# A change to a kernel

A Trainium2 kernel in Tile. Each change is traced through the code before it is run; then its result is given, and at the end why.

## The inputs

From the reference program:

~~~python
D_MODEL = 1024
BATCH = 1
SEQ = 256
DEPTH = 1
N_MIXERS = 2
D_FF = 4 * D_MODEL
EPS = 1e-6
GLA_HEADS = 4
GLA_DK = D_MODEL // 2
GLA_DV = D_MODEL
GLA_HEAD_K = GLA_DK // GLA_HEADS
GLA_HEAD_V = GLA_DV // GLA_HEADS
GLA_GATE_RANK = 16
GLA_GATE_NORM = 16.0
GLA_CHUNK = 64
GLA_IN = 2 * GLA_DK + 2 * GLA_DV + GLA_GATE_RANK
FOX_HEADS = 16
FOX_HEAD_DIM = D_MODEL // FOX_HEADS
FOX_BLOCK = 128
FOX_IN = 3 * D_MODEL + FOX_HEADS + D_MODEL
DEPTH_2 = 2
GRID_W = 64
CTX_LEN = 256
N_MIXERS_2 = 4
HEAD_DIM = 64
ROPE_THETA = 10000.0
NA_HEADS = 16
NA_WIN_H = 8
NA_WIN_W = 16
GQA_HEADS = 16
GQA_KV_HEADS = 4
SWA_HEADS = 16
SWA_KV_HEADS = 2
SWA_WINDOW = 128
Q_BLOCK = 128
LRU_WIDTH = D_MODEL
LRU_BLOCKS = 16
LRU_BLOCK_DIM = LRU_WIDTH // LRU_BLOCKS
CONV_WIDTH = 4
LRU_C = 8.0
FFN_HIDDEN = ((8 * D_MODEL + 2) // 3 + 255) // 256 * 256
N_MOD = 6
MASK_VALUE = -1e30
N_NA_LAYERS = (DEPTH_2 + 3) // N_MIXERS_2
N_GQA_LAYERS = (DEPTH_2 + 2) // N_MIXERS_2
def setup_inputs(seed=0):
    out = dict(first_inputs(seed))
    for name, value in second_inputs(seed + 1).items():
        if name != "x":
            out[name + "_2"] = value
    return out
def setup_inputs(seed=0):
    import zlib
    import numpy as np
    out = dict(_drawn_inputs(seed))
    spreads = {}
    factors = {'norm_mix_2': 8.0,
     'norm_ffn_2': 6.633,
     'norm_final_2': 2.713,
     'na_rpb_2': 8.0,
     'gqa_q_gain_2': 8.0,
     'gqa_k_gain_2': 8.0}
    for name, (base, spread) in spreads.items():
        noise = np.random.default_rng([zlib.crc32(name.encode()), seed]).standard_normal(out[name].shape)
        drawn = base * np.exp(spread * noise) if base else spread * noise
        out[name] = __import__('jax').numpy.asarray(drawn.astype(out[name].dtype))
    for name, factor in factors.items():
        out[name] = (out[name] * factor).astype(out[name].dtype)
    return out
~~~

## The kernel

This version passes the check below. Parts that the changes do not touch are left out, as marked.

~~~python
from contextlib import ExitStack
import numpy as np
import concourse.bass as bass
import concourse.tile as tile
from concourse import mybir
from concourse._compat import with_exitstack
F32 = mybir.dt.float32
F32R = mybir.dt.float32r
BF16 = mybir.dt.bfloat16
U8 = mybir.dt.uint8
AF = mybir.ActivationFunctionType
ALU = mybir.AluOpType
AX = mybir.AxisListType
P = 128
D = 1024
KD = D // P
S = 256
N2 = 2 * S
NT = S // P
EPS = 1e-6
NEG = -3.0e38
NF = 4096 // P
FH = 2816
NFT = FH // P
HALF = NFT // 2
LEVELS = (1, 2, 4, 8, 16, 32, 64)
C_IDENT, C_TRI, C_COS, C_SIN, C_END = 0, 128, 256, 384, 512
# ... lines 28 to 61 left out
UNITS = _units()
SLOT = {s: i for i, s in enumerate(dict.fromkeys(UNITS))}
@with_exitstack
def net(ctx, tc, x, xt, vecs, gk_w, gk_up, gk_b, g_onorm, wst, final_norm, ctx_in, ctx_t, ada, ada_b, cvec,
        norm_final, rpb, q_gain, k_gain, cmat, cmask, out):
    nc = tc.nc
    V, A, G, T = nc.vector, nc.scalar, nc.gpsimd, nc.tensor
    sb = ctx.enter_context(tc.tile_pool(name="sb", bufs=1))
    ps = ctx.enter_context(tc.tile_pool(name="ps", bufs=1, space=bass.MemoryType.PSUM))
    dr = ctx.enter_context(tc.tile_pool(name="dr", bufs=1, space=bass.MemoryType.DRAM))
    ctr = [0]
    def nm(s):
        ctr[0] += 1
        return f"{s}_{ctr[0]}"
    NT2 = 58
    NW = 12
    def t2(shape, dt=F32):
        return sb.tile([P] + shape, dt, tag="t", bufs=NT2, name=nm("t"))
    def p4(shape, dt=F32):
        return sb.tile([P] + shape, dt, tag="w", bufs=NW, name=nm("p"))
    def col(n=8):
        return sb.tile([P, n], F32, tag="c", bufs=40, name=nm("c"))
    def bank(dt=F32):
        return ps.tile([P, 512], dt, tag="bank", bufs=8, name=nm("b"))
    def const(shape, name, dt=F32):
        return sb.tile(shape, dt, name=name)
# ... lines 88 to 99 left out
    def bcast_row(dst, src, lo, n):
        nc.sync.dma_start(out=dst, in_=bass.AP(tensor=src.tensor, offset=src.offset + lo, ap=[[0, P], [1, n]]))
    raws, convs = {}, {}
    wpos = [0, 0, 0]
    cap = [3]
    def w_load(upto):
        while wpos[0] < min(upto, len(UNITS)):
            raw = sb.tile([P, 1024], F32, tag="raw", bufs=5, name=nm("raw"))
            nc.sync.dma_start(out=raw, in_=wst[SLOT[UNITS[wpos[0]]]])
            raws[wpos[0]] = raw
            wpos[0] += 1
    def w_split(upto):
        while wpos[1] < min(upto, len(UNITS)):
            i = wpos[1]
            raw = raws.pop(i)
            n = 512 if UNITS[i][0] == "h" and UNITS[i][1] == "ffn_out0" and (UNITS[i][2] % HALF) == HALF - 1 else 1024
            h = sb.tile([P, 1024], F32R, tag="w", bufs=NW, name=nm("wh"))
            l = sb.tile([P, 1024], F32R, tag="w", bufs=NW, name=nm("wl"))
            A.copy(out=h[:, :n], in_=raw[:, :n])
            V.tensor_tensor(out=l[:, :n], in0=raw[:, :n], in1=h[:, :n], op=ALU.subtract)
            convs[i] = (h, l)
            wpos[1] += 1
    def wnext(kind):
        i = wpos[2]
        assert UNITS[i][:len(kind)] == kind, (UNITS[i], kind)
        wpos[2] += 1
        w_load(max(i + 1, wpos[1]) + 4)
        w_split(i + 1)
        while wpos[1] < len(UNITS) and wpos[1] - wpos[2] + 1 < cap[0]:
            w_load(wpos[1] + 4)
            w_split(wpos[1] + 1)
        return convs.pop(i)
    def mm3(o, lh, ll, rh, rl, first, last):
        T.matmul(o, lhsT=lh, rhs=rh, start=first, stop=False)
        T.matmul(o, lhsT=ll, rhs=rh, start=False, stop=False)
        T.matmul(o, lhsT=lh, rhs=rl, start=False, stop=last)
    def inv_root(o, ms, n, eps=EPS):
        G.tensor_scalar(out=ms, in0=ms, scalar1=eps, scalar2=None, op0=ALU.add)
        G.tensor_tensor(out=o, in0=ms, in1=mhalf[:, 0:n], op=ALU.pow)
    def root_of(ms):
        V.scalar_tensor_tensor(out=ms[:, 2:3], in0=ms[:, 0:1], scalar=EPS, in1=ms[:, 1:2], op0=ALU.add, op1=ALU.add)
        G.tensor_tensor(out=ms[:, 3:4], in0=ms[:, 2:3], in1=mhalf[:, 0:1], op=ALU.pow)
        return ms[:, 3:4]
    def rstd_of(halves):
        junk = [t2([512]), t2([512])]
        ms = col()
        for hf in range(2):
            A.activation(out=junk[hf], in_=halves[hf], func=AF.Square, scale=1.0 / 32.0,
                         accum_out=ms[:, hf:hf + 1])
        return root_of(ms), junk
    def normed(halves):
        r, xn = rstd_of(halves)
        for hf in range(2):
            V.tensor_scalar(out=xn[hf], in0=halves[hf], scalar1=r, scalar2=None, op0=ALU.mult)
        return xn
    def to_T(*args):
        for _ in to_T_steps(*args):
            pass
    def to_T_steps(xns, dst, t0, scale=None, bias=None):
        n = P * len(xns)
        for k in range(KD):
            pt = bank()
            for i, xn in enumerate(xns):
                T.transpose(out=pt[:, i * P:(i + 1) * P], in_=xn[k // 4][:, (k % 4) * P:(k % 4 + 1) * P],
                            identity=ident)
            h, l = dst[k][0][:, t0:t0 + n], dst[k][1][:, t0:t0 + n]
            if scale is None:
                A.copy(out=h, in_=pt[:, :n])
                V.tensor_tensor(out=l, in0=pt[:, :n], in1=h, op=ALU.subtract)
            elif bias is None:
                A.activation(out=h, in_=pt[:, :n], func=AF.Copy, scale=scale[:, k:k + 1])
                V.scalar_tensor_tensor(out=l, in0=pt[:, :n], scalar=scale[:, k:k + 1], in1=h,
                                       op0=ALU.mult, op1=ALU.subtract)
            else:
                r = t2([n])
                if k % 2:
                    A.activation(out=r, in_=pt[:, :n], func=AF.Identity, scale=scale[:, k:k + 1],
                                 bias=bias[:, k:k + 1])
                else:
                    V.tensor_scalar(out=r, in0=pt[:, :n], scalar1=scale[:, k:k + 1], scalar2=bias[:, k:k + 1],
                                    op0=ALU.mult, op1=ALU.add)
                A.copy(out=h, in_=r)
                V.tensor_tensor(out=l, in0=r, in1=h, op=ALU.subtract)
            yield
    def new_T(n=KD):
        ts_ = [t2([2, S], F32R) for _ in range(n)]
        return [(z[:, 0, :], z[:, 1, :]) for z in ts_]
    def new_T2():
        return [(t2([N2], F32R), t2([N2], F32R)) for _ in range(KD)]
    def xs(X, k, t0, n):
        return X[k][0][:, t0:t0 + n], X[k][1][:, t0:t0 + n]
    def mm_f(o, u, X, k, t0, n, first, last):
        h, l = u
        mm3(o, h[:, k * P:(k + 1) * P], l[:, k * P:(k + 1) * P], *xs(X, k, t0, n), first, last)
    def mm_r(acs, u, xp, t, first, last):
        h, l = u
        for hf in range(2):
            c = slice(hf * 512, (hf + 1) * 512)
            mm3(acs[hf], xp[0][:, t * P:(t + 1) * P], xp[1][:, t * P:(t + 1) * P], h[:, c], l[:, c], first, last)
    def mm_h(o, u, j, xp, t, first, last):
        h, l = u
        c = slice(j * 512, (j + 1) * 512)
        mm3(o, xp[0][:, t * P:(t + 1) * P], xp[1][:, t * P:(t + 1) * P], h[:, c], l[:, c], first, last)
# ... lines 203 to 205 left out
    def mod(L, ci, v):
        assert (L, v) in ready
        return modc[(L, ci, v)]
    site = [0]
    def ada_jobs(jobs):
        steps = [(L, v, both, k) for L, v, both in jobs for k in range(KD)]
        loaded = {}
        def load(n):
            if n < len(steps):
                L, v, _, k = steps[n]
                loaded[n] = sb.tile([P, D], F32, tag="ada", bufs=2, name=nm("a"))
                nc.sync.dma_start(out=loaded[n], in_=ada[(L * 6 + v) * KD + k])
        later = []
        def advance():
            for z in list(later):
                if z[0] < site[0]:
                    z[0] = site[0]
                    if next(z[1], "end") == "end":
                        later.remove(z)
# ... lines 225 to 243 left out
    def ada_finish(L, v, n_c):
# ... lines 245 to 251 left out
        if v in (2, 5):
            yield
            for ci in range(n_c):
                grows[(L, ci, v)] = dr.tile([D], F32, name=nm("row"))
# ... lines 256 to 260 left out
    def load_gates(L, v):
        for ci in range(2):
            for half in range(2):
                if (L, ci, v) in grows:
                    gates[(L, ci, v, half)] = t2([512])
                    bcast_row(gates[(L, ci, v, half)], grows[(L, ci, v)], 512 * half, 512)
    def run(gen, n=1):
        for _ in range(n):
            next(gen, None)
    def ada_run(gen, n=1):
        site[0] += 1
        for _ in range(n):
            f = next(gen, None)
        if f is not None:
            f()
# ... lines 276 to 278 left out
    gkT, gkup, gkbias = t2([S]), t2([512]), t2([512])
    in_order = tc.manual_schedule(engines={mybir.EngineType.SP, mybir.EngineType.Activation, mybir.EngineType.DVE})
    in_order.__enter__()
    for n in range(KD // 2):
        nc.sync.dma_start(out=xraw[n], in_=xt[:, 2 * n:2 * n + 2, :])
# ... lines 284 to 287 left out
        for hf in range(2):
# ... lines 289 to 310 left out
    def later_operands():
        for n in range(2):
            mf = t2([4, P])
            m = min(4, len(LEVELS) - 4 * n)
            nc.sync.dma_start(out=mf[:, 0:m, :], in_=cmask[:, 4 * n:4 * n + m, :])
            G.tensor_copy(out=masks[:, 4 * n:4 * n + m, :], in_=mf[:, 0:m, :])
        bcast_row(gon, g_onorm, 0, 256)
    def conditioning():
        nc.sync.dma_start(out=bcol, in_=ada_b)
        for ci in range(2):
            bcast_row(crow[ci], cvec, ci * D, D)
    rx = [col() for _ in range(NT)]
    def norm_factors():
        for t in range(NT):
            r, _ = rstd_of(xin[t])
            G.tensor_copy(out=rx[t][:, 0:1], in_=r)
            G.tensor_tensor(out=rx[t][:, 1:2], in0=r, in1=r, op=ALU.mult)
            G.tensor_scalar(out=rx[t][:, 2:3], in0=r, scalar1=1.0 / 16.0, scalar2=None, op0=ALU.mult)
    qT, kT, bT = [[t2([2, S]) for _ in range(2)] for _ in range(3)]
    las, zs, es = [], [t2([512]) for _ in range(NT)], [t2([512]) for _ in range(NT)]
    def decay_sums(t):
        pb = bank()
        for h in range(4):
            T.matmul(pb[:, h * P:(h + 1) * P], lhsT=las[t][:, h * P:(h + 1) * P], rhs=tri, start=True, stop=True)
        for h in range(2):
            A.copy(out=bT[h][:, :, t * P:(t + 1) * P],
                   in_=pb[:, h * S:(h + 1) * S].rearrange("p (h t) -> p h t", h=2))
    for f in range(8):
# ... lines 339 to 370 left out
        if f == 5:
            later_operands()
            cap[0] = 5
        if f == 7:
            decay_sums(0)
    in_order.__exit__(None, None, None)
    in_order = tc.manual_schedule(engines={mybir.EngineType.Activation})
    in_order.__enter__()
    AT = [t2([4, P]) for _ in range(NT)]
    ATc = t2([4, P])
    ident4 = ident.rearrange("p (o t) -> p o t", o=1).to_broadcast([P, 4, P])
    def level_diag():
        yield
        for t in range(NT):
            pd = bank()
            sl = slice(t * P, (t + 1) * P)
            for h in range(4):
                T.matmul(pd[:, h * P:(h + 1) * P], lhsT=kT[h // 2][:, h % 2, sl], rhs=qT[h // 2][:, h % 2, sl],
                         start=True, stop=True)
            V.tensor_tensor(out=AT[t], in0=pd.rearrange("p (h t) -> p h t", h=4), in1=ident4, op=ALU.mult)
    def level(li):
# ... lines 392 to 408 left out
        for t in range(NT):
            pl = bank()
            for h in range(4):
                o = (h % 2) * S + t * P
                X = xf[h // 2][1][:, o:o + P]
# ... lines 414 to 435 left out
    def core_step():
        if open_:
            run(open_.pop(0))
        if core:
            open_.append(core.pop(0))
            run(open_[-1])
    vtok = []
    ac = [[bank() for _ in range(2)] for _ in range(NT)]
    for k in range(KD):
        u = wnext(("r", "w_in", k))
        for t in range(NT):
            mm_r(ac[t], u, xT[k], t, k == 0, k == KD - 1)
        if k == 0:
            decay_sums(1)
        if k == 2:
            conditioning()
        if k == 5:
            cap[0] = 3
        core_step()
    for t in range(NT):
        d = [t2([512]) for _ in range(2)]
        for hf in range(2):
# ... lines 458 to 463 left out
    def gate_half(hf, between):
        ac = [bank() for _ in range(NT)]
        for kp in range(4):
            u = wnext(("h", "w_in", 2 * kp, 2048 + 512 * hf))
            for j in range(2):
                k = 2 * kp + j
                for t in range(NT):
                    mm_h(ac[t], u, j, xT[k], t, k == 0, k == KD - 1)
            between(kp)
        for t in range(NT):
# ... lines 474 to 481 left out
        for hf in range(2):
# ... lines 483 to 494 left out
    def gated_heads(t, hf):
        for h in (2 * hf, 2 * hf + 1):
            vs = slice((h % 2) * 256, (h % 2 + 1) * 256)
            V.scalar_tensor_tensor(out=ys[t][hf][:, vs], in0=ost[t][hf][:, vs], scalar=sums[t][1][:, h:h + 1],
                                   in1=sg[t][hf][:, vs], op0=ALU.mult, op1=ALU.mult)
    yT = new_T()
    def heads_T(ks):
        for k in ks:
            pt = bank()
            for t in range(NT):
                T.transpose(out=pt[:, t * P:(t + 1) * P], in_=ys[t][k // 4][:, (k % 4) * P:(k % 4 + 1) * P],
                            identity=ident)
            h, l = yT[k]
            A.copy(out=h, in_=pt[:, :S])
            V.tensor_tensor(out=l, in0=pt[:, :S], in1=h, op=ALU.subtract)
# ... lines 510 to 514 left out
    def second(kp):
        if kp == 0:
            for t in range(NT):
                heads_out(t)
            for t in range(NT):
                gated_heads(t, 0)
        if kp == 2:
            heads_T(range(4))
        if kp in (1, 3):
            ada_run(adaA)
    gate_half(1, second)
    in_order.__exit__(None, None, None)
    def residual(res, ac):
        for hf in range(2):
            V.tensor_tensor(out=res[hf], in0=ac[hf], in1=res[hf], op=ALU.add)
    ac = [[bank() for _ in range(2)] for _ in range(NT)]
    late = []
    for k in range(KD):
# ... lines 533 to 536 left out
        if k < KD - 5:
            for t in range(NT):
                mm_r(ac[t], u, yT[k], t, k == 0, False)
        else:
            late.append((k, u))
    heads_T(range(4, KD))
    hT = new_T()
    for t in range(NT):
        for k, u in late:
            if (t, k) == (1, KD - 1):
                to_T([xin[0]], hT, 0, vc[:, V_FFN0, :])
            mm_r(ac[t], u, yT[k], t, False, k == KD - 1)
        residual(xin[t], ac[t])
    late.clear()
    def tok_up(src, us, finish):
        for t in range(NT):
            o = bank()
            for kp in range(4):
                if t == 0:
                    if kp == 3:
                        to_T([xn[1]], src, P, *finish[1:])
                    us.append(wnext(finish[0]))
                for j in range(2):
                    mm_h(o, us[kp], j, src[2 * kp + j], t, kp + j == 0, kp + j == 4)
            yield t, o
    def tok_T(r, t, zs):
        pt = bank()
        for i in range(len(zs)):
            T.transpose(out=pt[:, i * P:(i + 1) * P], in_=r[:, i * P:(i + 1) * P], identity=ident)
        for i, z in enumerate(zs):
            h, l = [y[:, t * P:(t + 1) * P] for y in z]
            A.copy(out=h, in_=pt[:, i * P:(i + 1) * P])
            V.tensor_tensor(out=l, in0=pt[:, i * P:(i + 1) * P], in1=h, op=ALU.subtract)
# ... lines 570 to 572 left out
    for t, o in tok_up(hT, us, (("h", "ff1"), vc[:, V_FFN0, :])):
# ... lines 574 to 576 left out
        toks.append(r)
    us.clear()
    ac = [[bank() for _ in range(2)] for _ in range(NT)]
    for t in range(NT):
        r, _ = rstd_of(xin[t])
        rr.append(col())
        G.tensor_tensor(out=rr[t][:, 0:1], in0=r, in1=r, op=ALU.mult)
    def ctx_tiles():
        ts_ = []
        for t in range(NT):
            c = [t2([512]) for _ in range(2)]
            for hf in range(2):
                nc.sync.dma_start(out=c[hf], in_=ctx_in[t * P:(t + 1) * P, hf * 512:(hf + 1) * 512])
            ts_.append(c)
        return ts_
# ... lines 592 to 614 left out
    def up1():
        u = wnext(("f", "ff1"))
        pu = bank()
        for k in range(KD):
            mm_f(pu[:, :S], u, hT, k, 0, S, k == 0, k == KD - 1)
        r = t2([S])
        A.activation(out=r, in_=pu[:, :S], func=AF.Relu)
        A.activation(out=r, in_=r, func=AF.Square)
        z = t2([2, S], F32R)
        A.copy(out=z[:, 0, :], in_=r)
        V.tensor_tensor(out=z[:, 1, :], in0=r, in1=z[:, 0, :], op=ALU.subtract)
        return z[:, 0, :], z[:, 1, :]
# ... lines 627 to 631 left out
    def na_bias(head):
        if head < 16:
            biases[head] = t2([NT, S])
            nc.sync.dma_start(out=biases[head], in_=rpb[head])
    for f in range(NF):
# ... lines 637 to 640 left out
        for t in range(NT):
            mm_r(ac[t], u, cur, t, f == 0, f == NF - 1)
        if f < 20:
            ada_run(adaA) if f % 4 != 3 else None
        elif f < 28:
            run(adaA, 8)
            ada_run(adaB) if f % 4 != 3 else None
        if f == 16:
# ... lines 649 to 651 left out
        elif f == 20:
            aT = new_T2()
            ctx_T = ctx_parts(rc, mod(0, 1, 1), mod(0, 1, 0))
            run(ctx_T)
        elif f > 20:
            run(ctx_T)
    na_bias(0)
    na_bias(1)
# ... lines 660 to 662 left out
    for hf in range(2):
        bcast_row(fnb[hf], final_norm, 512 * hf, 512)
    for t in range(NT):
        for hf in range(2):
            V.scalar_tensor_tensor(out=lat[t][hf], in0=ac[t][hf], scalar=rr[t][:, 0:1], in1=lat[t][hf],
                                   op0=ALU.mult, op1=ALU.add)
        r, _ = rstd_of(lat[t])
        for hf in range(2):
# ... lines 671 to 674 left out
    def v_half(hf, tiles, units=None, between=None):
        ac = {t: bank() for t in tiles}
        for kp in range(4):
# ... lines 678 to 682 left out
            for j in range(2):
                k = 2 * kp + j
                for t in tiles:
                    mm_h(ac[t], u, j, aT[k], t, k == 0, k == KD - 1)
            if tiles[0] == 0 or hf == 0 and kp < 3:
                ada_run(adaB)
# ... lines 689 to 807 left out
    def staged(units, fill, done):
        live, after = [], []
        for n in range(len(units) + 8):
            if after and next(after[0], "end") == "end":
                after.pop(0)
                if after:
                    next(after[0], None)
            if n < len(units):
                g = units[n]()
                next(g, None)
                live.append((n, g))
            fill(n)
            keep = []
            for m, g in sorted(live, key=lambda z: -z[0]):
                if m == n or next(g, "end") != "end":
                    keep.append((m, g))
                else:
                    after += done(m)
            live = keep
        assert not live
        for g in after:
            run(g, 9)
    for _ in na_proj(0):
        pass
    order = [(pr, e, kind) for pr in range(KD) for e in range(2) for kind in (2, 0, 1)]
    oc_acc = {}
    def oproj_ctx():
        ac = [bank() for _ in range(2)]
        oc_acc[0] = ac
        for kp in range(4):
            u = wnext(("h", "na_o", 2 * kp, 0))
            for j in range(2):
                k = 2 * kp + j
                while oT[k] is None:
                    yield
                for t in range(2):
                    mm_h(ac[t], u, j, oT[k], 2 + t, k == 0, k == KD - 1)
                    yield
    def chain():
        for pr in range(1, KD):
            yield from na_proj(pr)
        yield from oproj_ctx()
    steps = chain()
    run(steps, 5)
    def fill(n):
        if n < len(order):
            run(steps, (n + 1) * 16 // 6 - n * 16 // 6 if n < 40 else 2)
        if n % 6 == 0:
            ada_run(adaB, 100 if n == 36 else 1)
        if n == 42:
            load_gates(0, 2)
    def done(m):
        pr, r = divmod(m, 6)
        return [na_pv(pr)] if r == 5 else []
    staged([lambda z=z: na_unit(*z) for z in order], fill, done)
    def gated(res, acs, L, ci, v, hf):
        tmp = t2([512])
        V.tensor_tensor(out=tmp, in0=acs, in1=gates[(L, ci, v, hf)], op=ALU.mult)
        V.tensor_tensor(out=res[hf], in0=tmp, in1=res[hf], op=ALU.add)
    hc = ctx_tiles()
    run(steps, 100)
    for t in range(2):
        gated(hc[t], oc_acc[0][t], 0, 1, 2, 0)
    def o_half(hf, t0, res, ci, between=None):
        ac = [bank() for _ in range(2)]
        for kp in range(4):
            if kp == 2 and between is not None:
                between()
            u = wnext(("h", "na_o", 2 * kp, 512 * hf))
            for j in range(2):
                k = 2 * kp + j
                for t in range(2):
                    mm_h(ac[t], u, j, oT[k], t0 + t, k == 0, k == KD - 1)
        for t in range(2):
            gated(res[t], ac[t], 0, ci, 2, hf)
# ... lines 883 to 888 left out
    def ffn_act(pa, pg_, n):
        a = t2([n])
        A.activation(out=a, in_=pa[:, :n], func=AF.Silu)
        V.tensor_tensor(out=a, in0=pg_[:, :n], in1=a, op=ALU.mult)
        if n > S:
            h, l = t2([n], F32R), t2([n], F32R)
        else:
            z = t2([2, n], F32R)
            h, l = z[:, 0, :], z[:, 1, :]
        A.copy(out=h, in_=a)
        V.tensor_tensor(out=l, in0=a, in1=h, op=ALU.subtract)
        return h, l
    def ffn_up(L, src, n):
        ps_ = []
        for _ in range(2):
            u = wnext(("f", f"ffn_in{L}"))
            o = bank()
            for k in range(KD):
                mm_f(o[:, :n], u, src, k, 0, n, k == 0, k == KD - 1)
            ps_.append(o)
        return ffn_act(*ps_, n)
    def ffn_up_first(src):
        us, os_ = [], []
        for _ in range(4):
            us.append(wnext(("f", "ffn_in0")))
            os_.append(bank())
            for k in range(KD):
                mm_f(os_[-1][:, S:N2], us[-1], src, k, S, S, k == 0, k == KD - 1)
        to_T(xn, src, 0, mod(0, 0, 4), mod(0, 0, 3))
        z = []
        for n in range(4):
            for k in range(KD):
                mm_f(os_[n][:, 0:S], us[n], src, k, 0, S, k == 0, k == KD - 1)
            if n % 2:
                z.append(ffn_act(*os_[n - 1:n + 1], N2))
        return z
    def ffn_down0(hf, uu, tiles, between=None):
        ac = {t: bank() for t in tiles}
        for f2 in range(0, HALF, 2):
            u = wnext(("h", "ffn_out0"))
            for j in range(min(2, HALF - f2)):
                f = f2 + j
                for t in tiles:
                    mm_h(ac[t], u, j, uu[f], t, f == 0, f == HALF - 1)
            ada_run(adaC)
            if f2 == 4 and between is not None:
                between()
        for t in tiles:
            gated((lat + hc)[t], ac[t], 0, t // 2, 5, hf)
    gq, gkk = const([P, 64], "gq"), const([P, 64], "gkk")
    bcast_row(gq, q_gain, 0, 64)
    bcast_row(gkk, k_gain, 0, 64)
    cs = t2([2 * P])
    nc.sync.dma_start(out=cs, in_=cmat[:, C_COS:])
    tabs = {}
    for name, g in (("q", gq), ("k", gkk)):
        for t in range(NT):
            cg, sg_ = const([P, 64], f"cg{name}{t}"), const([P, 64], f"sg{name}{t}")
            cos = cs[:, 64 * t:64 * t + 64]
            sin = cs[:, P + 64 * t:P + 64 * t + 64]
            G.tensor_tensor(out=cg, in0=cos, in1=g, op=ALU.mult)
            sv, gv, dv = [z.rearrange("p (a b c) -> p a b c", a=2, b=2) for z in (sin, g, sg_)]
            for b in range(2):
                G.tensor_tensor(out=dv[:, :, b, :], in0=sv[:, :, b, :], in1=gv[:, :, 1 - b, :], op=ALU.mult)
            tabs[(name, t)] = (cg, sg_)
    for part in range(2):
        uu = []
        for f in range(HALF):
            if part == 0 and f < 2:
                uu += ffn_up_first(fT) if f == 0 else []
            else:
                uu.append(ffn_up(0, fT, N2))
            ada_run(adaC, 2)
        if part == 0:
            load_gates(0, 5)
            for hf in range(2):
                ffn_down0(hf, uu, (2, 3, 0, 1))
        else:
            for hf in range(2):
                ffn_down0(hf, uu, (2, 3))
            xn = [normed(t) for t in hc]
            ffn_down0(0, uu, (0, 1))
            bT2 = new_T2()
            ada_run(adaC, 100)
            cap[0] = 7
            ffn_down0(1, uu, (0, 1), lambda: to_T(xn, bT2, S, mod(1, 1, 1), mod(1, 1, 0)))
            xn = [normed(t) for t in lat]
    def bc_h(tab, nh):
        return tab.rearrange("p (o d) -> p o d", o=1).to_broadcast([P, nh, 64])
    def roped(y, nh, tab):
        cg, sg_ = tab
        a, b = t2([nh, 64]), t2([nh, 64])
        V.tensor_tensor(out=a, in0=y, in1=bc_h(cg, nh), op=ALU.mult)
        yield
        yv, bv = [z.rearrange("p h (a b c) -> p h a b c", a=2, b=2) for z in (y, b)]
        sv = sg_.rearrange("p (o a b c) -> p o a b c", o=1, a=2, b=2)
        for bb in range(2):
            V.tensor_tensor(out=bv[:, :, :, bb, :], in0=yv[:, :, :, 1 - bb, :],
                            in1=sv[:, :, :, bb, :].to_broadcast([P, nh, 2, 16]), op=ALU.mult)
        yield
        V.tensor_tensor(out=a, in0=a, in1=b, op=ALU.add)
        return a
    kHs = [t2([N2], F32R) for _ in range(4)]
    kLs = [t2([N2], F32R) for _ in range(4)]
    vg = [None] * 4
    kv_units = []
    def kv_steps(ac):
        for kp in range(4):
            if 2 in ac:
                kv_units.append(wnext(("h", "gqa_qkv", 2 * kp, D)))
                u = kv_units[-1]
            else:
                u = kv_units.pop(0)
            for j in range(2):
                k = 2 * kp + j
                for t in ac:
                    mm_h(ac[t], u, j, bT2[k], t, k == 0, k == KD - 1)
                    yield
    def kv_pass(tiles):
        ac = {t: bank() for t in tiles}
        for _ in kv_steps(ac):
            pass
        return ac
    def heads(src, n):
        return src[:, 0:64 * n].rearrange("p (h d) -> p h d", d=64)
    def kv_finish(ac, t):
        sq = t2([4, 64])
        ms, rs = col(), col()
        A.activation(out=sq, in_=heads(ac[t], 4), func=AF.Square, scale=0.125)
        vg[t] = t2([256])
        A.copy(out=vg[t], in_=ac[t][:, 256:512])
        yield
        V.tensor_reduce(out=ms[:, :4], in_=sq, axis=AX.X, op=ALU.add)
        inv_root(rs[:, :4], ms[:, :4], 4)
        if t >= 2:
            y = t2([4, 64])
            V.tensor_tensor(out=y, in0=heads(ac[t], 4), in1=bc_h(gkk, 4), op=ALU.mult)
        else:
            y = yield from roped(heads(ac[t], 4), 4, tabs[("k", t)])
        yield
        V.tensor_tensor(out=y, in0=y, in1=rs[:, :4].rearrange("p (h o) -> p h o", o=1).to_broadcast([P, 4, 64]),
                        op=ALU.mult)
        kd, ke = t2([4, 2, 64], F32R), t2([4, 2, 64], F32R)
        for u in range(2):
            A.copy(out=kd[:, :, u, :], in_=y)
        yield
        V.tensor_tensor(out=ke[:, :, 0, :], in0=y, in1=kd[:, :, 0, :], op=ALU.subtract)
        A.copy(out=ke[:, :, 1, :], in_=ke[:, :, 0, :])
        yield
        yield
        kv_T(t, (kd, ke))
    def kv_T(t, kde):
        pos = ((t + 2) % 4) * P
        for src, dst in zip(kde, (kHs, kLs)):
            pt = bank(F32R)
            for h in range(4):
                T.transpose(out=pt[:, h * P:(h + 1) * P], in_=src[:, h, :, :].rearrange("p u d -> p (u d)"),
                            identity=identr)
            for h in range(4):
                if dst is kHs:
                    A.copy(out=dst[h][:, pos:pos + P], in_=pt[:, h * P:(h + 1) * P])
                else:
                    V.tensor_copy(out=dst[h][:, pos:pos + P], in_=pt[:, h * P:(h + 1) * P])
    def q_proj(hf, ac):
        for kp in range(4):
            u = wnext(("h", "gqa_qkv", 2 * kp, 512 * hf))
            for j in range(2):
                k = 2 * kp + j
                for t in range(2):
                    mm_h(ac[t], u, j, bT2[k], t, k == 0, k == KD - 1)
                    yield
    q1_units = []
    def q_proj1(ac, t):
        for kp in range(4):
            if t == 0:
                q1_units.append(wnext(("h", "gqa_qkv", 2 * kp, 512)))
            for j in range(2):
                k = 2 * kp + j
                mm_h(ac[t], q1_units[kp], j, bT2[k], t, k == 0, k == KD - 1)
                yield
    qst, qf = {}, {}
    def q_finish(hf, ac, t):
        sq = t2([8, 64])
        ms, rs = col(), col()
        qf[(hf, t)] = rs
        A.activation(out=sq, in_=heads(ac[t], 8), func=AF.Square)
        yield
        V.tensor_reduce(out=ms, in_=sq, axis=AX.X, op=ALU.add)
        inv_root(rs, ms, 8, 64 * EPS)
        yield
        y = yield from roped(heads(ac[t], 8), 8, tabs[("q", t)])
        yield
        qds = []
        for j in range(2):
            qd = t2([4, 2, 64], F32R)
            A.copy(out=qd[:, :, 0, :], in_=y[:, 4 * j:4 * j + 4, :])
            qds.append(qd)
        yield
        for j, qd in enumerate(qds):
            V.tensor_tensor(out=qd[:, :, 1, :], in0=y[:, 4 * j:4 * j + 4, :], in1=qd[:, :, 0, :], op=ALU.subtract)
        yield
        yield
        for j, qd in enumerate(qds):
            pt = bank(F32R)
            for h in range(4):
                T.transpose(out=pt[:, h * P:(h + 1) * P], in_=qd[:, h, :, :].rearrange("p u d -> p (u d)"),
                            identity=identr)
            yield
            z = t2([4, P], F32R)
            A.copy(out=z, in_=pt.rearrange("p (h t) -> p h t", h=4))
            qst[(2 * hf + j, t)] = z
    def alternate(gens):
        while gens:
            for g in list(gens):
                if next(g, "end") == "end":
                    gens.remove(g)
                yield
    def beside(front, back):
        for _ in front:
            next(back, None)
    cap[0] = 3
    load_gates(1, 2)
    acx = kv_pass((2, 3))
    to_T(xn, bT2, 0, mod(1, 0, 1), mod(1, 0, 0))
    back = alternate([kv_finish(acx, t) for t in (2, 3)])
    aq = [bank(), bank()]
    beside(q_proj(0, aq), back)
    run(back, 100)
    aq0 = [aq[0], t2([512])]
    A.copy(out=aq0[1], in_=aq[1])
    back = alternate([q_finish(0, aq0, t) for t in range(2)])
    acl = {t: bank() for t in (0, 1)}
    beside(kv_steps(acl), back)
    run(back, 100)
    back = alternate([kv_finish(acl, t) for t in range(2)])
    aq = [bank(), bank()]
    def gqa_chain():
        yield from q_proj1(aq, 0)
        yield from alternate([q_proj1(aq, 1), q_finish(1, aq, 0)])
        q1_units.clear()
        yield from q_finish(1, aq, 1)
        for t, k in [(0, k) for k in range(KD)] + [(1, k) for k in range(KD // 2)]:
            if k == 0:
                oacc.append([bank() for _ in range(2)])
            while (k, t) not in og_done:
                yield
            u = wnext(("r", "gqa_o", k))
            if k >= KD // 2:
                held.append((k, u))
            mm_r(oacc[t], u, og[k], t, k == 0, k == KD - 1)
            if t == 1:
                run(out0)
            yield
        run(out0, 9)
        yield
        yield from to_T_steps([xn[0]], eT, 0, mod(1, 0, 4), mod(1, 0, 3))
    def attn_out(t):
        for hf in range(2):
            gated(lat[t], oacc[t][hf], 1, 0, 2, hf)
            yield
        r, y = rstd_of(lat[t])
        yield
        for hf in range(2):
            V.tensor_scalar(out=y[hf], in0=lat[t][hf], scalar1=r, scalar2=None, op0=ALU.mult)
        xn.append(y)
    oacc, og_done, held = [], set(), []
    out0 = attn_out(0)
    eT = new_T()
    chain_ = gqa_chain()
    for _ in range(11):
        run(chain_)
        run(back, 2)
    run(back, 100)
    og = [None] * KD
    def gqa_unit(head, t):
        kvh = head // 4
        sl = bank()
        q = qst[(kvh, t)][:, head % 4, :]
        T.matmul(sl, lhsT=q, rhs=kHs[kvh], start=True, stop=False)
        T.matmul(sl, lhsT=q, rhs=kLs[kvh], start=False, stop=True)
        yield
        mx = col()
        pl = t2([N2])
        r = qf[(head // 8, t)][:, head % 8:head % 8 + 1]
        V.tensor_reduce(out=mx[:, 0:1], in_=sl, axis=AX.X, op=ALU.max, negate=True)
        G.tensor_tensor(out=mx[:, 1:2], in0=mx[:, 0:1], in1=r, op=ALU.mult)
        yield
        A.activation(out=pl, in_=sl, func=AF.Exp, scale=r, bias=mx[:, 1:2], accum_out=mx[:, 2:3])
        yield
        V.reciprocal(out=mx[:, 3:4], in_=mx[:, 2:3])
        if t == 0 and head % 4 == 1:
            A.activation(out=pl, in_=pl, func=AF.Copy, scale=mx[:, 3:4])
        else:
            V.tensor_scalar(out=pl, in0=pl, scalar1=mx[:, 3:4], scalar2=None, op0=ALU.mult)
        yield
        pt = bank()
        for c in range(4):
            T.transpose(out=pt[:, c * P:(c + 1) * P], in_=pl[:, c * P:(c + 1) * P], identity=ident)
        yield
        probs[head] = t2([4, P])
        A.copy(out=probs[head], in_=pt.rearrange("p (c q) -> p c q", c=4))
    def gqa_pv(hp, t):
        po = bank()
        kvh = hp // 2
        for c in range(4):
            for e in range(2):
                T.matmul(po[e * 64:(e + 1) * 64, 0:P], lhsT=vg[(c + 2) % 4][:, kvh * 64:(kvh + 1) * 64],
                         rhs=probs[2 * hp + e][:, c, :], start=(c == 0), stop=(c == 3))
        del probs[2 * hp], probs[2 * hp + 1]
        yield
        if t == 0:
            z = t2([2, S], F32R)
            og[hp] = (z[:, 0, :], z[:, 1, :])
        o = [z[:, t * P:(t + 1) * P] for z in og[hp]]
        A.copy(out=o[0], in_=po[:, 0:P])
        V.tensor_tensor(out=o[1], in0=po[:, 0:P], in1=o[0], op=ALU.subtract)
        og_done.add((hp, t))
    gorder = [(h, t) for t in range(2) for h in range(16)]
    def qfill(n):
        run(chain_, 3 if n < 16 else 1)
    def qdone(m):
        head, t = gorder[m]
        return [gqa_pv(head // 2, t)] if head % 2 else []
    xn = []
    staged([lambda z=z: gqa_unit(*z) for z in gorder], qfill, qdone)
    run(chain_, 200)
    for ks in (held[:-1], held[-1:]):
        for hf in range(2):
            c = slice(hf * 512, (hf + 1) * 512)
            for k, (h, l) in ks:
                mm3(oacc[1][hf], og[k][0][:, P:S], og[k][1][:, P:S], h[:, c], l[:, c], False, k == KD - 1)
            if k == KD - 1:
                gated(lat[1], oacc[1][hf], 1, 0, 2, hf)
    xn.append(normed(lat[1]))
    load_gates(1, 5)
    nfb = [t2([512]) for _ in range(2)]
    for hf in range(2):
        bcast_row(nfb[hf], norm_final, 512 * hf, 512)
    ups = new_T(2)
    toks = []
    for t, o in tok_up(eT, us, (("g", "ffn_in1"), mod(1, 0, 4), mod(1, 0, 3))):
        r = t2([S])
        A.activation(out=r, in_=o[:, 0:S], func=AF.Silu)
        V.tensor_tensor(out=r, in0=o[:, S:N2], in1=r, op=ALU.mult)
        toks.append(r)
    us.clear()
    tok_T(toks[0], 0, ups)
    up2 = ffn_up(1, eT, S)
    tok_T(toks[1], 1, ups)
    ups.append(up2)
    ac = [[bank() for _ in range(2)] for _ in range(NT)]
    last = []
    for f in range(NFT):
        cur = ups.pop(0)
        if 3 <= f + 2 < NFT:
            ups.append(ffn_up(1, eT, S))
        u = wnext(("r", "ffn_out1", f))
        if f < NFT - 3:
            mm_r(ac[0], u, cur, 0, f == 0, False)
            for hf in range(2):
                mm_h(ac[1][hf], u, hf, cur, 1, f == 0, hf == 1 and f == NFT - 4)
        else:
            last.append((f, u, cur))
    def out_rows(t, lo, n, y):
        nc.sync.dma_start(out=out[t * P:(t + 1) * P, lo:lo + n], in_=y)
    def finish_cols(o, t, hf, lo, n, ms):
        c, g = slice(lo, lo + n), gates[(1, 0, 5, hf)][:, lo:lo + n]
        tmp, y = t2([n]), t2([n])
        V.tensor_tensor(out=tmp, in0=o, in1=g, op=ALU.mult)
        V.tensor_tensor(out=tmp, in0=tmp, in1=lat[t][hf][:, c], op=ALU.add)
        A.activation(out=y, in_=tmp, func=AF.Square, scale=1.0 / 32.0, accum_out=ms)
        z = t2([n])
        V.tensor_tensor(out=z, in0=tmp, in1=nfb[hf][:, c], op=ALU.mult)
        return z
    def last_mms(o, t, c0, n, first):
        for f, (h, l), xp in last:
            mm3(o, xp[0][:, t * P:(t + 1) * P], xp[1][:, t * P:(t + 1) * P], h[:, c0:c0 + n], l[:, c0:c0 + n],
                first and f == NFT - 3, f == NFT - 1)
    ms, zs_ = col(), []
    for hf in range(2):
        last_mms(ac[0][hf], 0, 512 * hf, 512, False)
        zs_.append(finish_cols(ac[0][hf], 0, hf, 0, 512, ms[:, hf:hf + 1]))
    r = root_of(ms)
    for hf in range(2):
        A.activation(out=zs_[hf], in_=zs_[hf], func=AF.Copy, scale=r)
        out_rows(0, 512 * hf, 512, zs_[hf])
    ms, zs_ = col(), []
    for n, (hf, lo, w) in enumerate(((0, 0, 512), (1, 0, 256), (1, 256, 256))):
        o = bank()[:, 0:w] if n else ac[1][0]
        last_mms(o, 1, 512 * hf + lo, w, n > 0)
        if n == 0:
            gated(lat[1], ac[1][1], 1, 0, 5, 1)
        zs_.append(finish_cols(o, 1, hf, lo, w, ms[:, n:n + 1]))
        if n == 1:
            V.scalar_tensor_tensor(out=ms[:, 3:4], in0=ms[:, 0:1], scalar=EPS, in1=ms[:, 1:2], op0=ALU.add, op1=ALU.add)
    V.tensor_tensor(out=ms[:, 2:3], in0=ms[:, 2:3], in1=ms[:, 3:4], op=ALU.add)
    G.tensor_tensor(out=ms[:, 4:5], in0=ms[:, 2:3], in1=mhalf[:, 0:1], op=ALU.pow)
    r = ms[:, 4:5]
    V.tensor_scalar(out=zs_[0], in0=zs_[0], scalar1=r, scalar2=None, op0=ALU.mult)
    out_rows(1, 0, 512, zs_[0])
    for n in (1, 2):
        A.activation(out=zs_[n], in_=zs_[n], func=AF.Copy, scale=r)
        out_rows(1, 256 + 256 * n, 256, zs_[n])
def _constants():
    cm = np.zeros((P, C_END), np.float32)
    cm[:, C_IDENT:C_IDENT + P] = np.eye(P, dtype=np.float32)
    j, i = np.meshgrid(np.arange(P), np.arange(P), indexing="ij")
    cm[:, C_TRI:C_TRI + P] = np.where(j <= i, np.float32(1.0 / 16.0), np.float32(0.0))
    inv = np.float32(1.0) / (np.float32(10000.0) ** (np.arange(0, 32, 2, dtype=np.float32) / np.float32(32)))
    tok = np.arange(S)
    for t in range(NT):
        tt = tok[t * P:(t + 1) * P]
        for a, pos in enumerate((tt // 64, tt % 64)):
            ang = (pos.astype(np.float32)[:, None] * inv.astype(np.float32)).astype(np.float32)
            c, s = np.cos(ang), np.sin(ang)
            o = C_COS + 64 * t + 32 * a
            cm[:, o:o + 16] = c
            cm[:, o + 16:o + 32] = c
            o = C_SIN + 64 * t + 32 * a
            cm[:, o:o + 16] = -s
            cm[:, o + 16:o + 32] = s
    mk = np.zeros((P, len(LEVELS), P), np.float32)
    for n, s in enumerate(LEVELS):
        mk[:, n, :] = (j // (2 * s) == i // (2 * s)) & (j % (2 * s) < s) & (i % (2 * s) >= s)
    return cm, mk
def _biases(rpb):
    p = np.arange(P)
    kc = np.arange(64)
    qc = 63 - p % 64
    start = np.clip(qc - 8, 0, 48)
    inside = (kc[None, :] >= start[:, None]) & (kc[None, :] < start[:, None] + 16)
    dr = (2 * np.arange(NT)[None, :, None] + p[:, None, None] // 64 + 4) + np.arange(4)[None, None, :]
    dc = np.where(inside, p[:, None] % 64 - 48 + kc[None, :], 0)
    idx = dr[:, :, :, None] * 31 + dc[:, None, None, :]
    flat = rpb.reshape(rpb.shape[0], -1)
    b = np.where(inside[None, :, None, None, :], flat[:, np.clip(idx, 0, flat.shape[1] - 1)], np.float32(-1e30))
    return b.reshape(rpb.shape[0], P, NT, S)
def _stream(w):
    a = np.zeros((len(SLOT), P, 1024), np.float32)
    for s, i in SLOT.items():
        m = w[s[1]]
        if s[0] == "f":
            c = s[2]
            a[i].reshape(P, KD, P)[...] = m[:, c:c + P].reshape(KD, P, P).transpose(1, 0, 2)
        elif s[0] == "r":
            a[i] = m[s[2] * P:(s[2] + 1) * P, s[3]:s[3] + 1024]
        elif s[0] == "g":
            k = s[2]
            a[i].reshape(P, 2, 2, 256)[...] = m.reshape(-1, P, 2, FH)[k:k + 2, :, :, :256].transpose(1, 0, 2, 3)
        else:
            k, c = s[2], s[3]
            n = 1 if s[1] == "ffn_out0" and k % HALF == HALF - 1 else 2
            a[i].reshape(P, 2, 512)[:, :n] = m[k * P:(k + n) * P, c:c + 512].reshape(n, P, 512).transpose(1, 0, 2)
    return a
def kernel(**inputs):
    import concourse.bacc as _bacc
    from concourse.bass_utils import run_bass_kernel_spmd as _run
    f = {k: np.asarray(v) for k, v in inputs.items()}
    def cols(v):
        return v.reshape(KD, P).T
    def features(a):
        return a.T.reshape(KD, P, S).transpose(1, 0, 2)
    vecs = np.stack([cols(f["l0_norm_mix"]), cols(f["l0_norm_ffn"]), cols(f["norm_mix_2"][0]),
                     cols(f["norm_mix_2"][1]), cols(f["norm_ffn_2"][0]), cols(f["norm_ffn_2"][1])], axis=1)
    wst = _stream({
        "w_in": f["l0_w_in"], "w_out": f["l0_w_out"], "ff1": f["l0_w_ff1"], "ff2": f["l0_w_ff2"],
        "na_qkv": f["na_w_qkv_2"][0], "na_o": f["na_w_o_2"][0], "ffn_in0": f["ffn_w_in_2"][0],
        "ffn_out0": f["ffn_w_out_2"][0], "gqa_qkv": f["gqa_w_qkv_2"][0], "gqa_o": f["gqa_w_o_2"][0],
        "ffn_in1": f["ffn_w_in_2"][1], "ffn_out1": f["ffn_w_out_2"][1],
    })
    ada = f["ada_w_2"].reshape(2, D, 6, KD, P).transpose(0, 2, 3, 4, 1).reshape(96, P, D)
    ada_b = f["ada_b_2"].reshape(2, 6, KD, P).transpose(3, 0, 1, 2)
    cvec = np.stack([f["c_2"].reshape(-1), f["c_ctx_2"].reshape(-1)])
    gk_w = f["l0_w_in"][:, 3072:3088].reshape(KD, P, 16).transpose(1, 0, 2).reshape(P, KD * 16)
    cm, mk = _constants()
    ins = [
        ("x", f["x"][0]), ("xt", features(f["x"][0])), ("vecs", vecs), ("gk_w", gk_w),
        ("gk_up", f["l0_w_gk_up"]), ("gk_b", f["l0_b_gk"].reshape(-1)),
        ("g_onorm", f["l0_g_onorm"]), ("wst", wst), ("final_norm", f["final_norm"]), ("ctx", f["ctx_2"][0]),
        ("ctxt", features(f["ctx_2"][0])),
        ("ada", ada), ("ada_b", ada_b), ("cvec", cvec), ("norm_final", f["norm_final_2"]),
        ("rpb", _biases(f["na_rpb_2"][0])), ("q_gain", f["gqa_q_gain_2"][0]), ("k_gain", f["gqa_k_gain_2"][0]),
        ("cmat", cm), ("cmask", mk),
    ]
    nc = _bacc.Bacc("TRN2", target_bir_lowering=False, num_devices=1)
    arrays, args = {}, []
    for name, a in ins:
        a = np.ascontiguousarray(a)
        arrays[f"in_{name}_dram"] = a
        args.append(nc.dram_tensor(f"in_{name}_dram", a.shape, mybir.dt.from_np(a.dtype), kind="ExternalInput").ap())
    args.append(nc.dram_tensor("out_0_dram", (S, D), F32, kind="ExternalOutput").ap())
    with tile.TileContext(nc) as tc:
        net(tc, *args)
    r = _run(nc, [arrays], core_ids=[0])
    return r.results[0]["out_0_dram"].reshape(1, S, D)
~~~

## The check

Each version is built for the chip and then run in the instruction-level simulator with its race detector on. The run must end, and the outputs must be finite and agree with the reference within bounds. A version can fail by a data race, a semaphore race, a deadlock, NaN or inf, wrong values, a read of memory that it has not written, or a refusal by the build. The simulator fills memory that was never written with NaN and refuses most reads of bytes that still belong to an earlier tile. Tile gives a tile its slot at its first write; tiles of one tag take their slots in the order in which the code first writes them, while other ready work may be reordered; a deadlock over slots is found when the kernel is built. The race detector takes semaphore waits and drains, with what follows from them, as order. Queue order serves between TensorE's matmuls and transposes, except in the row-tile case below; on another engine it does not order a compute instruction's write after an earlier compute instruction's read, whatever the distance. It also counts as data races, when nothing orders them, two engines on one PSUM bank and 32-partition quadrant, reads included; two matmuls from different row tiles of one tiling mode into one bank and quadrant; and two Pool instructions in which different Q7 cores both read or both write the same 16 partitions, the cores being counted from each operand's start partition. A wait on an engine's compute instruction covers its earlier compute instructions. Most reads of SBUF or PSUM bytes last written under another tensor's name are refused, padding included.

## Change 1, to the kernel above

~~~diff
--- before.py
+++ after.py
@@ -1108,25 +1108,34 @@
             next(back, None)
     cap[0] = 3
     load_gates(1, 2)
+    in_order = tc.manual_schedule(engines={mybir.EngineType.Activation, mybir.EngineType.DVE})
+    in_order.__enter__()
     acx = kv_pass((2, 3))
     to_T(xn, bT2, 0, mod(1, 0, 1), mod(1, 0, 0))
     back = alternate([kv_finish(acx, t) for t in (2, 3)])
+    acl = {t: bank() for t in (0, 1)}
+    beside(kv_steps(acl), back)
+    run(back, 100)
+    back = alternate([kv_finish(acl, t) for t in range(2)])
     aq = [bank(), bank()]
     beside(q_proj(0, aq), back)
     run(back, 100)
     aq0 = [aq[0], t2([512])]
     A.copy(out=aq0[1], in_=aq[1])
-    back = alternate([q_finish(0, aq0, t) for t in range(2)])
-    acl = {t: bank() for t in (0, 1)}
-    beside(kv_steps(acl), back)
+    aq = [bank(), bank()]
+    back = q_finish(0, aq0, 0)
+    projs = [q_proj1(aq, t) for t in range(2)]
+    for n in range(10):
+        run(projs[n // 8])
+        if n < 9:
+            run(back)
     run(back, 100)
-    back = alternate([kv_finish(acl, t) for t in range(2)])
-    aq = [bank(), bank()]
-    def gqa_chain():
-        yield from q_proj1(aq, 0)
-        yield from alternate([q_proj1(aq, 1), q_finish(1, aq, 0)])
-        q1_units.clear()
+    def finishes():
+        yield from q_finish(1, aq, 0)
+        yield from q_finish(0, aq0, 1)
+        run(projs[1], 9)
         yield from q_finish(1, aq, 1)
+    def oproj():
         for t, k in [(0, k) for k in range(KD)] + [(1, k) for k in range(KD // 2)]:
             if k == 0:
                 oacc.append([bank() for _ in range(2)])
@@ -1135,12 +1144,12 @@
             u = wnext(("r", "gqa_o", k))
             if k >= KD // 2:
                 held.append((k, u))
-            mm_r(oacc[t], u, og[k], t, k == 0, k == KD - 1)
-            if t == 1:
-                run(out0)
-            yield
+            for hf in range(2):
+                mm_h(oacc[t][hf], u, hf, og[k], t, k == 0, k == KD - 1)
+                if t == 1:
+                    run(out0)
+                yield
         run(out0, 9)
-        yield
         yield from to_T_steps([xn[0]], eT, 0, mod(1, 0, 4), mod(1, 0, 3))
     def attn_out(t):
         for hf in range(2):
@@ -1154,11 +1163,7 @@
     oacc, og_done, held = [], set(), []
     out0 = attn_out(0)
     eT = new_T()
-    chain_ = gqa_chain()
-    for _ in range(11):
-        run(chain_)
-        run(back, 2)
-    run(back, 100)
+    finish_, oproj_ = finishes(), oproj()
     og = [None] * KD
     def gqa_unit(head, t):
         kvh = head // 4
@@ -1202,16 +1207,20 @@
         o = [z[:, t * P:(t + 1) * P] for z in og[hp]]
         A.copy(out=o[0], in_=po[:, 0:P])
         V.tensor_tensor(out=o[1], in0=po[:, 0:P], in1=o[0], op=ALU.subtract)
+        yield
         og_done.add((hp, t))
     gorder = [(h, t) for t in range(2) for h in range(16)]
     def qfill(n):
-        run(chain_, 3 if n < 16 else 1)
+        if n < 6:
+            run(projs[1])
+        run(finish_, 2 if n < 16 else 1)
+        run(oproj_)
     def qdone(m):
         head, t = gorder[m]
         return [gqa_pv(head // 2, t)] if head % 2 else []
     xn = []
     staged([lambda z=z: gqa_unit(*z) for z in gorder], qfill, qdone)
-    run(chain_, 200)
+    run(oproj_, 200)
     for ks in (held[:-1], held[-1:]):
         for hf in range(2):
             c = slice(hf * 512, (hf + 1) * 512)
@@ -1220,6 +1229,7 @@
             if k == KD - 1:
                 gated(lat[1], oacc[1][hf], 1, 0, 2, hf)
     xn.append(normed(lat[1]))
+    in_order.__exit__(None, None, None)
     load_gates(1, 5)
     nfb = [t2([512]) for _ in range(2)]
     for hf in range(2):
~~~

### Trace

1. The diff, hunk by hunk.
 - Hunk 1: opens `manual_schedule` on Activation and DVE; moves the latent kv pass before `q_proj(0)`; the new `aq` takes two banks; `projs` holds two `q_proj1` generators; `q1_units.clear()` goes; `finishes` and `oproj` replace `gqa_chain`.
 - Hunk 2: `mm_r` becomes two `mm_h` calls with a yield after each. It touches `oacc` banks and "w" slots.
 - Hunk 3: the 11-trip warm-up loop goes; `finish_` and `oproj_` are made.
 - Hunk 4: a yield before `og_done.add`; `qfill` runs `projs[1]`, `finish_` and `oproj_`.
 - Hunk 5: the manual schedule closes after `normed(lat[1])`.

2. Unit order. Does the new sequence ask `wnext` for the same units in the same order? Before: four kv units, four q0, four q1, gqa_o 0..7, then 0..3. After: `kv_pass((2, 3))` takes the kv units, `kv_steps(acl)` only pops `kv_units`, then q0, q1, gqa_o 0..7, 0..3. It is the same order, so the assert holds whatever the left-out `_units` contains. `mm_h(..., hf, ...)` with `c = slice(j*512, ...)` covers the same columns as `mm_r`.

3. Names. `aq0` keeps the first `aq[0]`, and the copy of `aq[1]` goes into a t2 tile before `aq` is rebound. `projs` and `finishes` use the new list. `q1_units` is filled once and indexed 0..3, so losing the clear alters no index.

4. Are `qst` entries set before the units read them? `q_finish` has 10 yields: two, two in `roped`, then 5, 6, 7, 8, and one per transpose group. The 11th next ends it. `q_finish(0, aq0, 0)` is drained before the staging. `finish_` runs twice per fill: `qst[(2,0)]` is set at run 10 (n=4), `qst[(3,0)]` at run 11 (n=5); head 8 starts at n=8. `q_finish(0, aq0, 1)` ends at run 21 (n=10), and t=1 starts at n=16. `q_finish(1, aq, 1)` ends at run 31 (n=15), and head 8 at t=1 starts at n=24. This closes.

5. `projs[1]`: 2 steps in the ten-trip loop (n=8, 9), 6 in fills 0..5, making 8. All matmuls into `aq[1]` precede its `q_finish`, which starts at run 21. This closes.

6. Timing of `og_done`. Unit m first runs at n=m, its exp is at m+3-1=m+2, the scaling at m+3, the transposes at m+4 and the `probs` copy at m+5, because a unit is not advanced a second time in its own trip. For m=1: done at 6, pv matmuls at 7, copies at 8, `og_done` at 9 with the next pv's matmuls started in that trip. So `(hp,0)` is ready at 9+2hp and `(hp,1)` at 25+2hp.

7. `oproj_` runs once per fill. k=0: hf 0 at n=9, hf 1 at n=10. k=1: 11 and 12. k=7: 23 and 24. t=1, k=0: `(0,1)` is ready at n=25, so hf 0 is at n=25 and hf 1 at n=26.

8. "w" slots: 12, two per unit. With `cap[0] = 3`, `wnext` of unit i splits through i+2. At gqa_o 7: units 4, 5, 6 and 7 are alive (4..7 are in `held`, read again after the staging), plus the repeat units o'0 and o'1. That is 6 units, 12 slots, and fits since unit 3's two halves were issued at n=15 and 16. Earlier, four q1 units plus two ahead are also 12, and q0 is released by earlier matmuls.

9. At n=25 `wnext` returns o'0 and splits o'2 first: `A.copy(out=h...)` and `V.tensor_tensor(out=l...)`. Alive are four held units, o'0 and o'1: 12 slots. o'2 must wait for o'0's release, that is for both its `mm_h` calls. hf 1 comes only in `fill(26)`. In the earlier form `mm_r` did both halves in the same step. Can hf 1 run while the ACT copy of o'2 is waiting?

10. PSUM banks where that split stands, with every earlier ACT and DVE instruction finished: `oacc[0]` 2 (`run(out0)` has not yet run, since it follows the first t=1 matmul); `sl` of unit 25, of unit 24 (its reduce comes later in trip 25), and of unit 23 (its exp comes later in trip 25): 3; `pt` of unit 20 (its copy comes later in trip 25): 1; `po` of the pv begun at 25 (copies at 26): 1. Sum 7. Unit 22's `sl` was freed by its exp at 24, and `finish_` ended at n=15. `oacc[1][0]`, written by hf 0 at n=25, is the 8th. All 8 are taken.

11. `oacc[1][1]` has its first write at hf 1, n=26, and in code order the first writes of `pt` of unit 21 and `sl` of unit 26 come before. Three banks are needed and none is free. Who would free one? `gated(lat[0], oacc[0][0])` on DVE, the exp of unit 23 on ACT, the copy of `pt` 20 on ACT, the `po` copies on ACT and DVE. Each stands after o'2's split in code order on its engine. Hunk 1 keeps Activation and DVE in code order, so each is behind an instruction that has no "w" slot.

12. The cycle: o'2's h copy waits for o'0's slots; those wait for o'0's hf 1 matmuls; those wait for a bank; every bank release waits behind o'2's split. Even if `oacc[1][1]` could jump ahead of `pt` 21 and `sl` 26, it still needs a ninth bank. Could DVE escape by itself? o'2's l subtraction reads h and needs a slot too, so DVE is held at the same place.

13. Without the manual schedule the scheduler could have issued the exp or the copies ahead of the split, so hunk 2's split alone would not close the ring. The code gives `manual_schedule` no visible body; its name and the variable `in_order` fit order by code.

14. Remaining places. The accumulation groups in `oacc` are one per bank: `start` at k == 0 of each half, so no group clears another's bits, in line with the Trainium skill's page on PSUM, which has a first matmul clear the bits of its whole bank on the quadrants it writes. `assert not live`: the last unit, 31, ends at 36 and the loop goes to 39. New operands are the old kinds, so there is no new legality matter.

15. Weighing: values, names and generator counts all close. The slot ring at n=25 does not, and it rests on fixed counts (12 "w" slots, 8 banks) rather than timing. A deadlock found while building is forecast; the remaining doubt is how strictly the manual schedule holds the two engines.

Verdict before the run: it deadlocks (chance of passing: 13 in 100).

### Result

The version deadlocked.

~~~text
DeadlockException: Deadlock detected!
Tile raw_2231_10319 (needed by I-10320, InstDMACopy from kernel.py::108) is waiting for a slot of tag 'raw' of pool 'sb' (bufs=5); all of that tag's slots are held by raw_2152_10015, raw_2167_10073, raw_2182_10131, raw_2198_10190, raw_2214_10253.
Tile wh_2199_10192 (needed by I-10194, InstTensorCopy from kernel.py::118) is waiting for a slot of tag 'w' of pool 'sb' (bufs=12); all of that tag's slots are held by wh_2104_9829, wh_2123_9901, wh_2138_9959, wh_2153_10017, wh_2168_10075, wh_2183_10133, wl_2105_9830, wl_2124_9902, wl_2139_9960, wl_2154_10018, wl_2169_10076, wl_2184_10134.
Tile b_2204_10209 (needed by I-10210, InstMatmult from kernel.py::1191) is waiting for a slot of tag 'bank' of pool 'ps' (bufs=8); all of that tag's slots are held by b_2008_9484, b_2009_9485, b_2181_10128, b_2189_10156, b_2192_10169, b_2194_10176, b_2195_10185, b_2196_10188.
If the tiles on a line above must be live at the same time, raise bufs= for their tag or give some of them another tag.
  line 1390, in kernel: with tile.TileContext(nc) as tc:
~~~

## Trying a fix

Steps 9 to 12 found it: wh_2199 is o'2's h, wh_2168 belongs to o'0, and b_2204 is unit 21's pt. The repair can postpone o'2's split past o'0's second half; merging the halves alone would still need a ninth bank.

~~~diff
--- before.py
+++ after.py
@@ -1142,4 +1142,5 @@
             while (k, t) not in og_done:
                 yield
+            cap[0] = 3 - t
             u = wnext(("r", "gqa_o", k))
             if k >= KD // 2:
@@ -1222,4 +1223,5 @@
     staged([lambda z=z: gqa_unit(*z) for z in gorder], qfill, qdone)
     run(oproj_, 200)
+    cap[0] = 3
     for ks in (held[:-1], held[-1:]):
         for hf in range(2):
~~~

With a cap of 2, o'2 splits at n=27, o'3 at n=29 and the next unit at n=31, each after both halves of the unit whose slots it takes. Banks in code order peak at eight at n=25, then stay at seven or fewer. Six units fill the 12 slots exactly. The remaining risk is a race or another tag's shortage in code after this point, hidden until now; the counts outweigh it. Chance of passing: 84 in 100.

The patched version passed the check.

The run confirms that the patch, both lines together, cures the fault for the check; the patched version was not run on a chip. It gives up one unit of split-ahead from trip 25 to the end of the staging, and keeps the half steps and the pinned engines. The restoring line was not tested alone, so its need is not proven. No other printed place shows the same ring.

## Why change 1 failed

The deciding rule comes from code and message: with Activation and DVE held in code order, a slot that one of their instructions waits for must be freed by work emitted earlier, or by work that depends on nothing behind that instruction. Before the change there was no manual schedule here, so work that frees banks could pass a waiting split, and `mm_r` issued both halves of a unit in one step.

On a chip. The build stops while the instructions are being ordered, so no program exists and nothing reaches a chip.

The trace in hindsight. Steps 9 to 12 decided it and hold. Step 13 rested on a guess about `manual_schedule`, whose body is not printed. The message fits that reading, but the claim that free order would have escaped was not run: the patched version keeps the manual schedule and passes by splitting later. The message points at the `with tile.TileContext(nc)` line, whose exit does the scheduling, so every assert in `wnext` had already passed, as step 2 expected.

To carry over. When engines are pinned to code order and a matmul step is split over two trips, count "w" slots and PSUM banks at the trip where the prefetch needs a slot. Check that what must free it is emitted earlier, or does not depend on pinned work behind the waiting instruction.
